# A change to a kernel

A Trainium2 kernel in raw Bass. Each change is traced through the code before it is run; then its result is given, and at the end why.

## The inputs

From the reference program:

~~~python
D_MODEL = 1024
BATCH = 1
SEQ = 256
DEPTH = 1
EPS = 1e-5
HYENA_WIDTH = D_MODEL // 2
SHORT_CONV = 3
FILTER_EMB_DIM = 17
FILTER_BANDS = (FILTER_EMB_DIM - 1) // 2
FILTER_HIDDEN = 64
DECAY_TARGET = 1e-2
FAST_DECAY_PCT = 0.3
SLOW_DECAY_PCT = 1.5
ATTN_HEADS = 4
ATTN_HEAD_DIM = 64
ATTN_V_DIM = 2 * ATTN_HEAD_DIM
ATTN_WIDTH = ATTN_HEADS * ATTN_V_DIM
Q_BLOCK = 128
N_BRANCHES = 2
IN_COLS = 3 * HYENA_WIDTH + 3 * ATTN_WIDTH + N_BRANCHES * D_MODEL
N_EXPERTS = 32
TOP_K = 4
D_EXPERT = D_MODEL
SWIGLU_LIMIT = 7.0
SWIGLU_ALPHA = 1.702
EXPERT_BLOCK = 256
kernel_name = "hybrid_hyena_diffattn_moe_adaln"
~~~

The reference program's inputs, by name, type and shape:

~~~text
x: float32 [1, 256, 1024]
c: float32 [1, 1024]
w_ada: float32 [1, 1024, 6144]
b_ada: float32 [1, 6144]
norm_mix_g: float32 [1, 1024]
w_in: float32 [1, 1024, 5120]
b_in: float32 [1, 5120]
hy_conv_w: float32 [1, 3, 1536]
hy_conv_b: float32 [1, 1536]
filt_w1: float32 [1, 17, 64]
filt_b1: float32 [1, 64]
filt_w2: float32 [1, 64, 64]
filt_b2: float32 [1, 64]
filt_w3: float32 [1, 64, 64]
filt_b3: float32 [1, 64]
filt_w4: float32 [1, 64, 1024]
filt_freq: float32 [1, 64]
hy_d_skip: float32 [1, 512]
lambda_qk: float32 [1, 4, 64]
attn_subln_g: float32 [1, 128]
w_hy_out: float32 [1, 512, 1024]
w_attn_out: float32 [1, 512, 1024]
w_mix_out: float32 [1, 1024, 1024]
norm_ffn_g: float32 [1, 1024]
w_router: float32 [1, 1024, 32]
b_router: float32 [1, 32]
w_gate_up: float32 [1, 32, 1024, 2048]
b_gate_up: float32 [1, 32, 2048]
w_down: float32 [1, 32, 1024, 1024]
b_down: float32 [1, 32, 1024]
final_norm_g: float32 [1024]
~~~

## The kernel

This version passes the check below. Parts that the changes do not touch are left out, as marked.

~~~python
import math
from contextlib import ExitStack
import concourse.bass as bass
from concourse import mybir
F32 = mybir.dt.float32
I32 = mybir.dt.int32
U32 = mybir.dt.uint32
ALU = mybir.AluOpType
ACT = mybir.ActivationFunctionType
AX = mybir.AxisListType
P = 128
D = 1024
L = 256
TT = L // P
KD = D // P
# ... lines 16 to 18 left out
E = 32
# ... lines 20 to 24 left out
EPS = 1e-5
# ... lines 26 to 34 left out
TABW = _at
TAB1 = TAB["tri"][0]
C_C, C_BHY, C_BQ, C_BK, C_BG, C_W, C_CB, C_DS, C_SG, C_F, C_BA, C_GM, C_ROW = \
# ... lines 38 to 41 left out
def host_tables():
# ... lines 43 to 45 left out
    ang = 2.0 * np.pi * np.outer(t, f) / (2 * L)
# ... lines 47 to 57 left out
    tab = np.zeros((P, TABW), np.float32)
# ... lines 59 to 69 left out
    dist = np.abs(np.arange(L)[:, None] - np.arange(L)[None, :]).reshape(TT, P, L)
# ... lines 71 to 102 left out
def build(nc, a, out):
    with ExitStack() as ctx:
# ... lines 105 to 119 left out
        ps = ctx.enter_context(nc.psum_tensor("ps", [P, 8, 512], F32))
        def at(name, off=0, words=None):
            o, w = regions[name]
            words = w - off if words is None else words
            assert off + words <= w, name
            return arena[:, o + off:o + off + words]
        def tab(name):
            o, w = TAB[name]
            return at("tab", o, w)
# ... lines 129 to 131 left out
        ident, tri, iota, ones, lane = tab("ident"), tab("tri"), tab("iota"), tab("ones"), tab("lane32")
        dist = tab("dist").rearrange("p (q k) -> p q k", q=TT)
# ... lines 134 to 140 left out
        hT = at("ht").rearrange("p (k t) -> p k t", k=KD)
# ... lines 142 to 154 left out
        kA = at("kf", 0, 1024).rearrange("p (f c) -> p f c", f=2)
        kN = at("kf", 1024, 512)
        kB = at("kf", 1536, 1024).rearrange("p (f c) -> p f c", f=2)
# ... lines 158 to 173 left out
        wr_scaled = at("cs").rearrange("p (k e) -> p k e", k=KD)
# ... lines 175 to 186 left out
        ss, rs, ss4, fin_pre, root = tiny(2), tiny(2), tiny(4), tiny(2), tiny(2)
        lamcol, lam2, negm, sums, rinv, rlam = tiny(1), tiny(2), tiny(4), tiny(4), tiny(4), tiny(2)
        oss, ors, nwt = tiny(4), tiny(4), tiny(8)
        log = tiny(64).rearrange("p (t e) -> p t e", t=TT)
# ... lines 191 to 208 left out
        pos_k = at("g1b", 0, 256).rearrange("p (k t e) -> p k t e", k=TOPK, t=TT)
        rank = tiny(64).rearrange("p (t e) -> p t e", t=TT)
        wrk2 = tiny(64).rearrange("p (t e) -> p t e", t=TT)
        cntT2 = at("cs", 0, 128)
# ... lines 213 to 219 stand in the diff
        Wt = at("ht", 1280, 256).rearrange("p (t s) -> p t s", t=TT)
        Wtmp = at("ht", 1536, 256).rearrange("p (t s) -> p t s", t=TT)
        Pw = at("ht", 1792, 256).rearrange("p (t q) -> p t q", t=TT)
        actT = tab("dist").rearrange("p (j s) -> p j s", j=4)
        actT2 = at("actT2").rearrange("p (j s) -> p j s", j=4)
        u_sb, s_sb, g_sb = at("kf", 2024, 512), at("g1b", 0, 512), at("g1b", 512, 512)
# ... lines 226 to 230 left out
        hid = at("qm", 0, 256)
        ang, turns = at("kt", 0, 256), at("kt", 256, 256)
        def col(c, p0=0, p1=P):
            return prmT[p0:p1, c:c + 1]
        def sem(name):
            return ctx.enter_context(nc.semaphore(name))
# ... lines 237 to 243 stand in the diff
            s_ps s_sb negm_rdy exp_done a_rdy aT_ps aT_sb o_ps o_sq on_rdy oT_ps oT_sb
            rb_ps rb_sb pj_ps pj_sb gat_rdy mix_ps x1_rdy out0_done x1_sq  x1T_ps bc_sb x1T_dve x1T_act exc_sb
# ... lines 246 to 252 stand in the diff
        s_last = [sem(f"last_down_in{c}") for c in range(4)]
        pj_bank = (0, 1, 4, 5)
        class Steps:
# ... lines 256 to 264 left out
        def sig(eng, ins, name, value):
            ins.then_inc(S[name], 1)
            eng.wait_ge(S[name], value)
# ... lines 268 to 319 left out
        fgB = slots[fixed_slot[1]][:, 0:D]
# ... lines 321 to 323 left out
        def _(sp):
# ... lines 325 to 341 left out
            for n, b in enumerate(blocks):
# ... lines 343 to 353 left out
                if n in tables:
                    dst, src, name = tables[n]
                    sp.dma_start(dst, src).then_inc(S[name], 16)
            def gate_up(place_, expert, j):
                dst, landed, _ = place_
                src = w_gu[expert, j] if isinstance(expert, int) else w_gu[bass.ds(expert, 1), j]\
                    .rearrange("o p n -> p (o n)")
                sp.dma_start(dst, src).then_inc(landed, 16)
            def down(place_, expert, c):
                dst, landed, _ = place_
                src = w_dn[expert, c] if isinstance(expert, int) else w_dn[bass.ds(expert, 1), c]\
                    .rearrange("o p n -> p (o n)")
                sp.dma_start(dst, src).then_inc(landed, 16)
# ... lines 367 to 407 left out
            def looped_pair(p, e_a, e_b):
                sp.wait_ge(S["loop_y"], p)
# ... lines 410 to 426 left out
            sp.wait_ge(S["half_used"], 1)
            sp.dma_start(first_again[:, 0:2048], w_dn[1, 1][:, 0:2048]).then_inc(S["half_in"], 16)
# ... lines 429 to 439 left out
            sp.wait_ge(S["fin_rdy"], 1)
            sp.dma_start(out[0, P:2 * P, 512:1024], fin[:, 1, 512:1024]).then_inc(S["out_done"], 16)
            sp.wait_ge(S["fin_act"], 1)
            sp.dma_start(out[0, 0:P, 0:512], fin[:, 0, 0:512]).then_inc(S["out_done"], 16)
            sp.wait_ge(S["fin_rdy"], 2)
# ... lines 445 to 448 left out
        def _(pool):
            pool.wait_ge(S["filt_sb"], TT)
# ... lines 451 to 454 left out
        def _(pe):
            mm = pe.matmul
            def bank(b, n=512, o=0):
                return ps[:, b, o:o + n]
            def front_in(b):
                pe.wait_ge(s_front[where[b] % 6], front_count(b))
# ... lines 461 to 467 stand in the diff
                n = where[("ada", 0, j)]
                for kk in range(2):
                    if j == 3 and kk == 0:
# ... lines 471 to 474 left out
                    for q in range(4):
                        last = mm(ps[32 * q:32 * q + 32, b, :], cs[:, k, :], w[:, kk, q * 512:(q + 1) * 512],
                                  start=(k == 0), stop=(k == KD - 1))
                last.then_inc(S["ada_used"], 1)
            def ada_sum(g, b):
                pe.wait_ge(S["weighted"], 4 * g)
                for q in range(4):
                    last = mm(ps[32 * q:32 * q + 32, b, :], ones[:, 0:32], ada_total[:, q * 512:(q + 1) * 512],
                              start=True, stop=True)
                last.then_inc(S["ada_used"], 1)
            def ada_cols(g, b):
                for j in range(4):
                    last = pe.transpose(bank(b, 128, j * 128), adr[g][:, j * P:(j + 1) * P], ident)
                return last
            turned_in = (1, 2, 4, 5)
            def rows_turned(ks):
                for k in ks:
                    for t in range(TT):
                        last = pe.transpose(bank(turned_in[k // 2], 128, (k % 2) * 256 + t * 128), xn[:, t, k * P:(k + 1) * P],
                                            ident)
# ... lines 495 to 504 stand in the diff
                    mm(bank(4 + 2 * s + t), hid[0:64, t * P:(t + 1) * P], w4[0:64, s * HW:(s + 1) * HW],
                       start=True, stop=True).then_inc(S["f4_ps"], 1)
            pe.wait_ge(S["tab_in"], 16)
# ... lines 508 to 510 left out
            pe.wait_ge(S["filt_sb"], 1)
            rows_turned((4, 5))
            pe.wait_ge(S["filt_sb"], 2)
            rows_turned((6, 7)).then_inc(S["xT_ps"], 1)
            ada_first(3, 3)
            def spectrum(b, f0, taps):
                for t in range(TT):
                    last = mm(bank(b), dft[:, t, f0:f0 + P], taps[:, t, :], start=(t == 0), stop=(t == TT - 1))
# ... lines 519 to 524 left out
            def unit(n):
                blk, half = n // 2, n % 2
# ... lines 527 to 538 left out
                if blk == 5:
                    for k in range(KD):
                        last = mm(bank(b), hT[:, k, half * P:(half + 1) * P], w[:, k, :],
                                  start=(k == 0), stop=(k == KD - 1))
                else:
                    for c in range(2):
                        cc = 2 * half + c
                        for k in range(KD):
# ... lines 547 to 550 left out
                            last = mm(bank(b, 256, c * 256), w[:, k, cc * P:(cc + 1) * P], hT[:, k, :],
# ... lines 552 to 569 left out
            for t in range(TT):
                for c in range(CT):
                    last = pe.transpose(bank(3 + t, 128, c * 128), vT[:, c, t * P:(t + 1) * P], ident)
# ... lines 573 to 585 left out
            def scores(m):
                if m:
                    pe.wait_ge(S["s_sb"], 2 * m)
                for j in (2 * m, 2 * m + 1):
                    t, h = j // HEADS, j % HEADS
                    for c in range(2):
                        half = slice(64 * c, 64 * c + 64)
# ... lines 593 to 662 left out
            def heads_turned(t):
                pe.wait_ge(S["on_rdy"], t + 1)
                for h in range(HEADS):
                    last = pe.transpose(bank(3, 128, h * 128), on[:, h * P:(h + 1) * P], ident)
                last.then_inc(S["oT_ps"], 1)
            def project(i, src, w, o):
                for k in range(CT):
                    last = mm(bank(pj_bank[i % 4], 256, o), w[:, k, i * P:(i + 1) * P], src[:, k, :],
# ... lines 671 to 687 left out
            def mixed(t, c0, n, k):
                w = mix[0][:, k, c0:c0 + n] if k < 4 else mix[1][:, c0 // 512, k - 4, c0 % 512:c0 % 512 + n]
                return mm(bank(7 if c0 == 768 else 2 * t + c0 // 512, n), merged[:, k, t * P:(t + 1) * P], w,
# ... lines 691 to 708 left out
            turned_bank = ((4, 5), (6, 5))
            def residual_turned(t, ks):
                for k in ks:
                    last = pe.transpose(bank(turned_bank[t][k // 4], 128, (k % 4) * 128), x1[:, t, k * P:(k + 1) * P], ident)
# ... lines 713 to 721 stand in the diff
                last = mixed(1, 512, 256, k)
            last.then_inc(S["mix_ps"], 1)
            pe.wait_ge(S["x1_rdy"], 3)
            residual_turned(1, range(4)).then_inc(S["x1T_ps"], 1)
            for k in range(4, KD):
                last = mixed(1, 768, 256, k)
            last.then_inc(S["mix_ps"], 1)
            pe.wait_ge(S["rb_sb"], 2)
            pe.wait_ge(S["x1T_dve"], 1)
            router(0, range(4))
# ... lines 732 to 742 stand in the diff
                for h in range(2):
                    for b in range(2):
                        mm(ps[64 * h:64 * h + 64, 4 + b, :], mask[E * b:E * b + E, s, :],
                           sel_bias[E * b:E * b + E, h * 512:(h + 1) * 512], start=True, stop=False)
            def ranks(o, m):
                n = m.shape[2]
                mm(bank(1, 2 * n, o), tri, m.rearrange("p t e -> p (t e)"), start=True, stop=False, skip_group_check=True)
                return mm(bank(1, n, o + n), ones, m[:, 0, :], start=False, stop=True, skip_group_check=True)
# ... lines 751 to 755 left out
            def gather0(t, c):
                for k in (2 * c, 2 * c + 1):
                    last = mm(bank(7 - c % 2, 128, (c // 2) * 256 + (k % 2) * 128), xn[:, t, k * P:(k + 1) * P], Sel[:, t, :],
                              start=(t == 0 and k % 2 == 0), stop=(t == 1), skip_group_check=True)
                return last
            def counts():
                pe.wait_ge(S["m_rdy"], 1)
                ranks(64, M)
                mm(bank(1, 32, 192), ones, M[:, 0, :], start=True, stop=False)
                mm(bank(1, 32, 192), ones, M[:, 1, :], start=False, stop=True)
                for t in range(TT):
                    last = mm(ps[0:32, 1, 256:384], M[:, t, :], ones, start=(t == 0), stop=(t == TT - 1))
                last.then_inc(S["cnt_ps"], 1)
            def expert_sums():
                pe.wait_ge(S["cnt_sb"], 2)
                mm(bank(1, 48, 384), cntT2[0:E, :], tri[0:E, 0:48], start=True, stop=True).then_inc(S["ex_ps"], 1)
            def gather(p):
                pe.wait_ge(S["sel_rdy"], p + 1)
                for half in range(2):
                    b = 7 - half
                    if half and isinstance(p, int) and p == 1:
                        pe.wait_ge(S["gt_sb"], 1)
                    for kk in range(4):
                        k = 4 * half + kk
                        for t in range(TT):
                            last = mm(bank(b, 128, kk * 128), xn[:, t, k * P:(k + 1) * P], Sel[:, t, :],
                                      start=(t == 0), stop=(t == TT - 1))
                    last.then_inc(S["ga_done"], 1)
            def gate_up_block(p, s, j):
# ... lines 785 to 787 left out
                for kk in range(2):
                    k = 2 * j + kk
                    for b in range(2):
                        for h in range(2):
                            o = kk * 2048 + b * 1024 + h * 512
                            last = mm(ps[64 * h:64 * h + 64, 4 + b, :], hTp[:, k, s * 64:(s + 1) * 64],
                                      w[:, o:o + 512], start=False, stop=(k == KD - 1))
                    if first and kk == 0:
                        last.then_inc(S["half_used"], 1)
# ... lines 797 to 801 left out
            def act_transpose():
                for j in range(4):
                    last = pe.transpose(bank(7, 128, j * 128), act_o[:, j * P:(j + 1) * P], ident)
# ... lines 805 to 874 left out
            def down_b(p):
# ... lines 876 to 882 left out
                if isinstance(p, int) and p == 0:
                    pe.wait_ge(S["half_in"], 16)
# ... lines 885 to 931 left out
            pe.wait_ge(S["loop_y"], n_pairs)
            scattered(0, 0, True).then_inc(S["sc_part"], 1)
            pe.wait_ge(S["y_rdy"], n_pairs * 2)
            for t, h in ((0, 1), (1, 0), (1, 1)):
                scattered(t, h, True).then_inc(S["sc_part"], 1)
        @block.scalar
        def _(act):
            A = nc.scalar.activation
            step = Steps(act, S["act_step"])
# ... lines 941 to 944 left out
                    o = g * 2048 + q * 512
                    act.dma_start(adr[g][32 * q:32 * q + 32, :], a["b_ada"][0, o:o + 512].partition_broadcast(32))\
                        .then_inc(S["ada_in"], 16)
# ... lines 948 to 955 stand in the diff
            sine(1)
            sine(2)
            sine(3)
            act.wait_ge(S["mc_sb"], 1)
            act.wait_ge(S["xT_ps"], 1)
            for k in range(KD // 2, KD):
                A(hT[:, k, :], ps[:, k // 2 + 2, (k % 2) * 256:(k % 2) * 256 + 256], ACT.Identity,
                  scale=modc[:, 0, 2 + k // 4, k % 4:k % 4 + 1], bias=modc[:, 0, k // 4, k % 4:k % 4 + 1])\
                    .then_inc(S["h1_act"], 1)
            act.wait_ge(S["kA_ps"], 1)
            step(A(kA[:, 0, :], ps[:, 6, :], ACT.Copy))
            step(A(kN, ps[:, 6, :], ACT.Copy))
            sig(act, A(kA[:, 1, :], ps[:, 7, :], ACT.Copy), "kA_sb", 1)
# ... lines 969 to 977 left out
            for b in range(2):
                act.dma_start(sel_bias[E * b:E * b + E, :], a["b_gate_up"][0, :, D * b:D * (b + 1)]).then_inc(S["gub_in"], 16)
            act.dma_start(at("br"), a["b_router"][0].partition_broadcast(P)).then_inc(S["br_in"], 16)
            def evacuate(n):
                act.wait_ge(S["u_ps"], n + 1)
                for c in range(2):
                    src = ps[:, n % 3, c * 256:(c + 1) * 256]
                    i = 2 * n + c
                    if n < 6:
                        last = A(uraw[:, i, 1:257], src, ACT.Identity, bias=col(C_BHY + i))
                    elif n < 8:
                        h = i - 12
                        last = A(qT[:, h, :], src, ACT.Identity, bias=col(C_BQ + h))
                    elif n < 10:
                        last = A(kT[:, i - 16, :], src, ACT.Identity, bias=col(C_BK + i - 16))
                    else:
                        last = A(gate_hy[:, i - 24, :], src, ACT.Sigmoid, bias=col(C_BG + i - 24))
# ... lines 995 to 998 left out
            for t in range(TT):
                act.wait_ge(S["vt_ps"], t + 1)
                A(vtc[:, t, :], ps[:, 3 + t, :], ACT.Copy).then_inc(S["vt_sb"], 1)
            act.wait_ge(S["lam_a"], 1)
            sig(act, A(lam2, lam2, ACT.Exp), "lam_e", 1)
            for n in range(12, 16):
                evacuate(n)
            def every_partition(dst, g, q):
                for r in range(4):
                    last = A(dst[32 * r:32 * r + 32, :], adr[g][32 * q:32 * q + 32, :], ACT.Copy)
# ... lines 1009 to 1013 left out
            for j in range(2 * HEADS):
                act.wait_ge(S["negm_rdy"], j + 1)
                for c in range(2):
                    last = A(sc[j % 2][:, c, :], sc[j % 2][:, c, :], ACT.Exp, scale=0.125,
                             bias=negm[:, 2 * (j % 2) + c:2 * (j % 2) + c + 1],
# ... lines 1019 to 1023 left out
                if j % 2:
# ... lines 1025 to 1028 left out
                    for c in range(2):
                        last = A(gate_at[2 * m + c], ps[:, m % 3, c * 256:(c + 1) * 256], ACT.Identity,
                                 bias=col(C_BG + 8 + 2 * m + c))
                    last.then_inc(S["u_sb"], 1)
                if j in (4, 7):
# ... lines 1034 to 1037 left out
                    A(at("bv"), ps[:, 6 + t, :], ACT.Square).then_inc(S["o_sq"], 1)
            for n, g in enumerate((at("uc", 2048, 1024), at("ur", 2048, 1024))):
                act.wait_ge(S["u_sb"], 16 + 2 * n)
                A(g, g, ACT.Sigmoid).then_inc(S["gat_rdy"], 1)
# ... lines 1042 to 1046 left out
            def row_squares(t, h, ready):
                act.wait_ge(S["x1_rdy"], ready)
                if 2 * t + h:
                    act.wait_ge(S["x1_sq"], 2 * t + h)
# ... lines 1051 to 1065 stand in the diff
                    k = 4 * n + c
                    last = A(hTp[:, k, :], ps[:, 7, (2 * n + c) * P:(2 * n + c + 1) * P], ACT.Identity, scale=gs2(k), bias=sh2(k))
                last.then_inc(S["ga0_act"], 1)
            act.wait_ge(S["top_rdy"], 1)
            A(gexp, gexp, ACT.Exp).then_inc(S["top_exp"], 1)
            def sigmoid(i):
                act.wait_ge(S["g_rdy"], i + 1)
                A(s_sb, g_sb, ACT.Sigmoid, scale=1.702).then_inc(S["sig_rdy"], 1)
            def act_copy(i, dst=actT):
                act.wait_ge(S["tr_done"], i + 1)
                A(dst.rearrange("p j s -> p (j s)"), ps[:, 7, :], ACT.Copy).then_inc(S["actT_rdy"], 1)
            def gathered_half(p, half):
                act.wait_ge(S["ga_done"], p * 2 + (half + 3))
                for kk in range(4):
                    k = 4 * half + kk
                    last = A(hTp[:, k, :], ps[:, 7 - half, kk * P:(kk + 1) * P], ACT.Identity,
                             scale=gs2(k), bias=sh2(k))
                last.then_inc(S["ga_sb"], 1)
            def gathered(p):
                for half in range(2):
                    gathered_half(p, half)
            def pair_of(p):
# ... lines 1088 to 1090 left out
                if isinstance(p, int) and p == 0:
                    act.wait_ge(S["gt_ps"], 1)
                    A(GT[64:64 + E, :], ps[0:E, 6, 0:256], ACT.Copy).then_inc(S["gt_sb"], 1)
# ... lines 1094 to 1107 left out
                looped_pair(p)
            A(root[:, 0:1], ones[:, 0:1], ACT.Sqrt)
            for t in range(TT):
                for h in range(2):
# ... lines 1112 to 1121 stand in the diff
                    .then_inc(S["fin_act"], 1)
            act.wait_ge(S["fin_act"], 2)
            act.dma_start(out[0, 0:P, 512:1024], fin[:, 0, 512:1024]).then_inc(S["out0_done"], 16)
        @block.vector
        def _(v):
            V = nc.vector
            step = Steps(v, S["dve_step"])
            def rstd1(dst, src, n, done=None):
                m, t = nwt[:, 0:1], nwt[:, 4:5]
                step(V.tensor_scalar(m, src, -0.5 / n, -0.5 * EPS, ALU.mult, ALU.add))
                step(V.tensor_scalar(dst.bitcast(I32), m.bitcast(I32), -0.5, float(0x5F3759DF - 1077936128), ALU.mult, ALU.add))
                for n in range(3):
                    step(V.scalar_tensor_tensor(t, dst, m, dst, ALU.mult, ALU.mult))
                    last = V.scalar_tensor_tensor(dst, t, 1.5, dst, ALU.add, ALU.mult)
                    if n < 2 or done is None:
                        step(last)
                if done is not None:
                    last.then_inc(done, 1)
            def rstd_start(dst, src, n):
                w = dst.shape[1]
                m = nwt[:, 0:w]
                step(V.tensor_scalar(m, src, 1.0 / n, EPS, ALU.mult, ALU.add))
                step(V.tensor_scalar(dst.bitcast(I32), m.bitcast(I32), -0.5, float(0x5F3759DF), ALU.mult, ALU.add))
            def rstd_round(dst, done=None):
                w = dst.shape[1]
                m, t = nwt[:, 0:w], nwt[:, 4:4 + w]
                step(V.scalar_tensor_tensor(t, dst, -0.5, dst, ALU.mult, ALU.mult))
                step(V.tensor_tensor(t, t, m, ALU.mult))
                last = V.scalar_tensor_tensor(dst, t, 1.5, dst, ALU.add, ALU.mult)
                if done is None:
                    step(last)
                else:
                    last.then_inc(done, 1)
            def rstd(dst, src, n, done=None):
                rstd_start(dst, src, n)
                rstd_round(dst)
                rstd_round(dst)
                rstd_round(dst, done)
            def angle(n, src):
                step(V.tensor_scalar(ang[0:64, :], src, col(C_F + n - 1, 0, 64), col(C_F + 3, 0, 64), ALU.add, ALU.mult))
                magic = 1.5 * 2.0 ** 23
                step(V.tensor_scalar(turns[0:64, :], ang[0:64, :], 1.0 / TWO_PI, magic, ALU.mult, ALU.add))
                step(V.tensor_scalar(turns[0:64, :], turns[0:64, :], -magic, None, ALU.add))
# ... lines 1165 to 1171 stand in the diff
            v.wait_ge(S["sig_c"], 1)
            cb = at("on", 0, 8)
            step(V.tensor_tensor(cb, at("cs", 0, 8), prmT[:, C_C:C_C + 8], ALU.mult))
# ... lines 1175 to 1186 stand in the diff
            for t in range(TT):
                v.wait_ge(S["f4_ps"], 2 * t + 2)
                step(V.tensor_tensor(kminus[:, t, :], ps[:, 4 + t, :], decay[:, t, :], ALU.mult))
                if t == 0:
# ... lines 1191 to 1194 left out
                sig(v, V.tensor_tensor(kminus[:, t, :], kminus[:, t, :], kback, ALU.subtract), "filt_sb", t + 1)
            def ada_rows(g, b, gains):
                v.wait_ge(S["ada_used"], 4 + g)
                v.wait_ge(S["ada_in"], 16 * 8)
                sig(v, V.tensor_tensor(adr[g], ps[:, b, :], adr[g], ALU.add), f"ada{g}_sb", 1)
                if gains is not None:
                    r = slice(gains, gains + 64)
                    v.wait_ge(S["gain_in"], 16 * 2)
                    sig(v, V.scalar_tensor_tensor(adr[g][r, :], adr[g][r, :], 1.0, gain[r, :], ALU.add, ALU.mult),
                        f"ada{g}_sb", 2)
            def ada_columns(g, b):
                v.wait_ge(S["mc_ps"], g + 1)
                src = ps[:, b, :].rearrange("p (j q r) -> p q j r", j=4, q=4)[:, :, :, 0]
                sig(v, V.tensor_copy(modc[:, g, :, :], src), "mc_sb", g + 1)
# ... lines 1209 to 1213 left out
            sig(v, V.scalar_tensor_tensor(modc[:, 0, 2:4, :], modc[:, 0, 2:4, :], 1.0,
# ... lines 1215 to 1217 left out
            for k in range(KD // 2):
                V.tensor_scalar(hT[:, k, :], ps[:, 1 + k // 2, (k % 2) * 256:(k % 2) * 256 + 256], modc[:, 0, 2, k:k + 1],
                                modc[:, 0, 0, k:k + 1], ALU.mult, ALU.add).then_inc(S["h1_sb"], 1)
            v.wait_ge(S["tab_in"], 16)
            step(V.tensor_copy(ef[:, 0:E], tab("item")[:, 0:E]))
# ... lines 1223 to 1228 left out
            sig(v, V.tensor_reduce(lam2, lprod, AX.X, ALU.add), "lam_a", 1)
# ... lines 1230 to 1236 left out
            sig(v, V.tensor_copy(kB[:, 1, :], ps[:, 7, :]), "kf_done", 1)
            def weigh_pair(g, pair):
                for j in (2 * pair, 2 * pair + 1):
# ... lines 1240 to 1242 left out
                    for kk in range(2):
# ... lines 1244 to 1246 left out
                        else:
                            ins = V.scalar_tensor_tensor(ada_total, w[:, kk, :], c, ada_total, ALU.mult, ALU.add)
                        if kk:
                            sig(v, ins, "weighted", 4 * (g - 1) + j + 1)
# ... lines 1251 to 1284 left out
            def logits(j):
                t, h = j // HEADS, j % HEADS
                s = sc[j % 2]
                v.wait_ge(S["s_ps"], 2 * (j // 2) + 2)
                d = dist[:, t, :].unsqueeze(1).to_broadcast([P, 2, L])
                sig(v, V.scalar_tensor_tensor(s, d, -8.0 * SLOPES[h], ps[:, 4:6, (j % 2) * 256:(j % 2) * 256 + 256],
                                              ALU.mult, ALU.add), "s_sb", j + 1)
                m = negm[:, 2 * (j % 2):2 * (j % 2) + 2]
                step(V.tensor_reduce(m, s, AX.X, ALU.max))
                V.tensor_scalar(m, m, -0.125, None, ALU.mult).then_inc(S["negm_rdy"], 1)
            def difference(j):
# ... lines 1296 to 1302 left out
                sig(v, V.scalar_tensor_tensor(ab[j % 2], s[:, 0, :], rinv[:, o:o + 1], s[:, 1, :], ALU.mult, ALU.add),
# ... lines 1304 to 1323 left out
            logits(0)
            logits(1)
# ... lines 1326 to 1330 left out
            sig(v, V.tensor_tensor(y_hyT, x0T, vT, ALU.mult), "yhy_rdy", 1)
# ... lines 1332 to 1334 left out
            for j in range(1, 2 * HEADS):
                if j + 1 < 2 * HEADS:
                    logits(j + 1)
# ... lines 1338 to 1341 left out
                if j == 1:
# ... lines 1343 to 1345 left out
                    sig(v, V.tensor_tensor(at("br"), at("br"), ps[:, 2, 0:E], ALU.add), "rb_sb", 1)
                    sig(v, V.tensor_tensor(wr_scaled, wr, gs_cols, ALU.mult), "rb_sb", 2)
                elif j == 5:
                    head_squares(0)
                    rstd_start(ors, oss, P)
                    rstd_round(ors)
                elif j == 6:
                    rstd_round(ors)
                    rstd_round(ors)
            head_turned(0)
            head_squares(1)
            rstd(ors, oss, P)
# ... lines 1358 to 1360 left out
            for i in range(KD):
# ... lines 1362 to 1366 left out
                sig(v, V.tensor_tensor(merged[:, i, :], mt[:, 0:256], mt[:, 256:512], ALU.add), "pj_sb", i + 1)
            v.wait_ge(S["bc_sb"], 2)
            def rows_of(p):
                src = ohI[:, bass.ds(p * 2, 2)] if not isinstance(p, int) else ohI[:, 2 * p:2 * p + 2]
                V.tensor_copy(mask, src.unsqueeze(2).to_broadcast([P, 2, SLOTS])).then_inc(S["mask_rdy"], 1)
            def residual(t, c0, n, ready, count):
                v.wait_ge(S["mix_ps"], ready)
# ... lines 1374 to 1398 stand in the diff
            for t in range(TT):
                step(V.max_index(where8[:, t, :].bitcast(U32), top8[:, t, :], log[:, t, :]))
            step(V.tensor_copy(which, where8[:, :, 0:TOPK].rearrange("p t k -> p k t").bitcast(U32)))
# ... lines 1402 to 1404 left out
            sig(v, V.tensor_reduce(M01, oh01.rearrange("p k t e -> p t e k"), AX.X, ALU.add), "m01_rdy", 1)
            step(V.tensor_tensor(mrs, M01, rs.unsqueeze(2).to_broadcast([P, TT, 2]), ALU.mult))
# ... lines 1407 to 1409 left out
            for t in range(TT):
                for e in range(2):
# ... lines 1412 to 1415 left out
                    else:
                        v.wait_ge(S["dve_step"], step.n)
                        last.then_inc(S["sel_rdy" if t else "sel0_rdy"], 1)
            sig(v, V.tensor_reduce(M, oh.rearrange("p k t e -> p t e k"), AX.X, ALU.add), "m_rdy", 1)
            topv = top8[:, :, 0:TOPK].rearrange("p t k -> p k t")
            sig(v, V.tensor_tensor(gexp, topv, topv[:, 0, :].unsqueeze(1).to_broadcast([P, TOPK, TT]), ALU.subtract),
# ... lines 1422 to 1431 left out
            def blocks_beyond(dst, cnt, tmp, signal=None):
                step(V.tensor_scalar(dst, cnt, 64.0, None, ALU.is_gt))
                for n, edge in enumerate((128.0, 192.0)):
                    step(V.tensor_scalar(tmp, cnt, edge, None, ALU.is_gt))
                    ins = V.tensor_tensor(dst, dst, tmp, ALU.add)
                    sig(v, ins, signal, n + 1) if signal else step(ins)
# ... lines 1438 to 1441 left out
            def positions():
                step(V.tensor_tensor(inc, exc[:, 0:E], nov, ALU.add))
                step(V.tensor_tensor(tmpe, exc[:, 0:E], tab("item")[:, 0:E], ALU.subtract))
# ... lines 1445 to 1448 left out
                step(V.tensor_tensor(wrk, wrk, wide(tab("item")[:, 0:E]), ALU.add))
# ... lines 1450 to 1453 left out
            def activate(i, done, st):
                v.wait_ge(S["consumed"], done)
                sig(v, V.tensor_scalar(g_sb, ps[:, 4, :], 7.0, None, ALU.min), "g_rdy", i + 1)
# ... lines 1457 to 1460 left out
            def select(st):
                for k in range(TOPK):
                    for t in range(TT):
# ... lines 1464 to 1466 left out
                        else:
                            ins = V.scalar_tensor_tensor(Sel[:, t, :], iota, s, Sel[:, t, :], ALU.is_equal, ALU.add)
# ... lines 1469 to 1487 left out
            def y_copy(done, s, out_bank=6, first_half=None):
                v.wait_ge(S["consumed"], done)
# ... lines 1490 to 1508 left out
            def expert_weights():
                for k in range(TOPK):
# ... lines 1511 to 1513 left out
                    else:
                        step(V.tensor_tensor(wrk, oh[:, k, :, :], g2, ALU.mult))
                        sig(v, V.tensor_tensor(G, G, wrk, ALU.add), "g_all", k + 1)
            def item_tables():
                step(V.tensor_tensor(cmpI, inc.unsqueeze(1).to_broadcast([P, EXTRA, E]),
                                     tab("item")[:, 0:EXTRA].unsqueeze(2).to_broadcast([P, EXTRA, E]), ALU.is_le))
# ... lines 1520 to 1523 left out
                step(V.tensor_scalar(tmpe[:, 0:8], tab("odd"), exc[:, 40:41], None, ALU.is_le))
                step(V.tensor_reduce(pairs_f[:, 0:1], tmpe[:, 0:8], AX.X, ALU.add))
                step(V.tensor_scalar(pairs_f[:, 0:1], pairs_f[:, 0:1], float(E // 2), None, ALU.add))
                sig(v, V.tensor_copy(table_i[0:1, 0:ITEMS], ef[0:1, :]), "tables", 1)
                for n in range(1, 3):
                    step(V.tensor_scalar(pairs_f[:, n:n + 1], pairs_f[:, 0:1], -float(n), None, ALU.add))
                sig(v, V.tensor_copy(table_i[0:1, 48:51], pairs_f[0:1, 0:3]), "tables", 2)
            def down_bias_scaled():
                v.wait_ge(S["bc_sb"], 4)
                v.wait_ge(S["bd_in"], 16)
                sig(v, V.tensor_tensor(b_down[64:64 + E, :], b_down[64:64 + E, :], gate2B[64:64 + E, :], ALU.mult), "bd_sb", 1)
            def pair_of(p, st):
# ... lines 1536 to 1538 left out
                else:
                    y_copy(used(p, 0), 1, 6, "loop_y")
# ... lines 1541 to 1549 left out
                y_copy(used(p, B0), 0, 6, "loop_y" if isinstance(p, int) else None)
# ... lines 1551 to 1556 left out
            def looped_pair(p, st):
# ... lines 1558 to 1569 left out
                y_copy(used(p, PAIR), 1, 5, "loop_y")
# ... lines 1571 to 1573 left out
            with v.Fori(1, FIXED) as p:
                st = Steps(v, S["dve_loop"], p * PER - PER)
# ... lines 1576 to 1580 left out
            with v.Fori(FIXED, n_pairs) as p:
                st = Steps(v, S["dve_loop"], p * PER - PER)
                looped_pair(p, st)
                assert st.n == PER, (st.n, PER)
            v.wait_ge(S["fg_in"], 16)
            def scaled_by_g(t, h):
# ... lines 1587 to 1605 stand in the diff
            V.tensor_scalar(fin[:, 1, 0:512], fin[:, 1, 0:512], rs[:, 1:2], None, ALU.mult).then_inc(S["fin_rdy"], 1)
def kernel(**inputs):
    import numpy as np
    import concourse.bacc as bacc
# ... lines 1610 to 1616 left out
    for name, v in given.items():
        if name == "w_gate_up":
            v = v[0].reshape(E, 4, 2, P, 2 * FE).transpose(0, 1, 3, 2, 4).reshape(E, 4, P, 4 * FE)
        elif name == "w_down":
            v = v[0].reshape(E, 2, 4, P, D).transpose(0, 1, 3, 2, 4).reshape(E, 2, P, 4 * D)
# ... lines 1622 to 1630 left out
    out = nc.dram_tensor("out_0", (1, L, D), F32, kind="ExternalOutput").ap()
# ... lines 1632 to 1634 left out
~~~

## The check

Each version is built for the chip and then run in the instruction-level simulator with its race detector on. The run must end, and the outputs must be finite and agree with the reference within bounds. A version can fail by a data race, a semaphore race, a deadlock, NaN or inf, wrong values, a read of memory that it has not written, or a refusal by the build. The simulator fills memory that was never written with NaN and refuses most reads of bytes that still belong to an earlier tile. The race detector takes semaphore waits and drains, with what follows from them, as order. Queue order serves between TensorE's matmuls and transposes, except in the row-tile case below; on another engine it does not order a compute instruction's write after an earlier compute instruction's read, whatever the distance. It also counts as data races, when nothing orders them, two engines on one PSUM bank and 32-partition quadrant, reads included; two matmuls from different row tiles of one tiling mode into one bank and quadrant; and two Pool instructions in which different Q7 cores both read or both write the same 16 partitions, the cores being counted from each operand's start partition. A wait on an engine's compute instruction covers its earlier compute instructions. Most reads of SBUF or PSUM bytes last written under another tensor's name are refused, padding included.

## Change 1, to the kernel above

~~~diff
--- before.py
+++ after.py
@@ -213,7 +213,7 @@
         mrs = tiny(4).rearrange("p (t e) -> p t e", t=TT)
         M01 = tiny(4).rearrange("p (t e) -> p t e", t=TT)
         oh01 = at("g1b", 256, 16).rearrange("p (k t e) -> p k t e", k=TOPK, t=TT)
-        mixed_gate, squares = tab("dist"), at("kf", 2024, 512)
+        mixed_gate, squares, router_parts = tab("dist"), at("kf", 2024, 512), at("kf", 2024, 256)
         GT = oh_words
         hTp = at("ht", 0, 1024).rearrange("p (k s) -> p k s", k=KD)
         Sel = at("ht", 1024, 256).rearrange("p (t s) -> p t s", t=TT)
@@ -237,7 +237,7 @@
         names = """tab_in late_in x_in prm_in filt_in w4_in ada_half in_half decay_in dft_in inv_in ada_in lam_in bv_in br_in wr_in gain_in
             gub_in bd_in fg_in out_done bd_sb
             pad_zero sig_c silu_c
-            f1_ps f2_ps f3_ps f4_ps ang_1 ang_2 ang_3 hid_1 hid_2 hid_3 filt_sb
+            f1_ps f2_ps f3_ps f4_ps ang hid filt_sb
             weighted x_sq xn_rdy xT_ps ada_used ada0_sb ada1_sb ada2_sb mc_ps
             mc_sb h1_sb h1_act kA_ps kN_ps kB_ps kA_sb kf_done
             u_ps u_sb v_sb vT_rdy vt_ps vt_sb V_ps Y_rdy yT_ps yhy_rdy lam_a lam_e
@@ -246,7 +246,7 @@
             log_ps top_rdy top_exp m_rdy rank_ps cnt_ps cnt_sb ex_ps g_all gt_ps gt_sb tables sel0_rdy m01_rdy ga0_act ga0_dve
             consumed tr_done sc_done ga_done pt_done
             g_rdy sig_rdy act_rdy actT_rdy y_rdy ga_sb pt_sb sel_rdy wt_rdy mask_rdy
-            sc_part fin_sq fin_pre fin_root fin_rs fin_act fin_rdy loop_y dve_step act_step dve_loop half_used half_in""".split()
+            sc_part rt_ps rt_sb fin_sq half_mean rooted fin_rs fin_act fin_rdy loop_y dve_step act_step dve_loop half_used half_in""".split()
         S = {n: sem(n) for n in names}
         s_front = [sem(f"front_in{j}") for j in range(6)]
         s_slot = [sem(f"slot_in{k}") for k in range(11)]
@@ -461,7 +461,7 @@
                 return block_view(b)
             pe.wait_ge(S["filt_in"], 16)
             mm(ps[0:64, 0, 0:256], w1[0:17, :], zT[0:17, :], start=True, stop=True).then_inc(S["f1_ps"], 1)
-            pe.wait_ge(S["hid_1"], 1)
+            pe.wait_ge(S["hid"], 1)
             mm(ps[0:64, 1, 0:256], w2[0:64, :], hid[0:64, :], start=True, stop=True).then_inc(S["f2_ps"], 1)
             def ada_first(b, j):
                 w = block_view(("ada", 0, j))
@@ -495,10 +495,10 @@
                 return last
             pe.wait_ge(S["silu_c"], 1)
             ada_first(3, 0)
-            pe.wait_ge(S["hid_2"], 1)
+            pe.wait_ge(S["hid"], 2)
             mm(ps[0:64, 2, 0:256], w3[0:64, :], hid[0:64, :], start=True, stop=True).then_inc(S["f3_ps"], 1)
             ada_first(3, 1)
-            pe.wait_ge(S["hid_3"], 1)
+            pe.wait_ge(S["hid"], 3)
             pe.wait_ge(S["w4_in"], 16)
             for t in range(TT):
                 for s in range(2):
@@ -713,9 +713,14 @@
                 return last
             def router(t, ks):
                 for k in ks:
-                    last = mm(bank(0, E, E * t), hT[:, k, t * P:(t + 1) * P], wr_scaled[:, k, :],
-                              start=(k == 0), stop=(k == KD - 1))
+                    g = 32 * (k % 4)
+                    last = mm(ps[g:g + 32, 0, t * P:(t + 1) * P], wr_scaled[:, k, :], hT[:, k, t * P:(t + 1) * P],
+                              start=(k < 4), stop=(k >= 4))
                 return last
+            def logits(t):
+                pe.wait_ge(S["rt_sb"], t + 1)
+                mm(ps[:, 1, 256 + E * t:256 + E * t + E], router_parts[:, t * P:(t + 1) * P], tab("quad"),
+                   start=True, stop=True).then_inc(S["log_ps"], 1)
             pe.wait_ge(S["x1_rdy"], 2)
             residual_turned(0, range(KD)).then_inc(S["x1T_ps"], 1)
             for k in range(4, KD):
@@ -732,11 +737,13 @@
             pe.wait_ge(S["x1_rdy"], 5)
             pe.wait_ge(S["x1T_act"], 1)
             residual_turned(1, range(4, KD)).then_inc(S["x1T_ps"], 1)
-            router(0, range(4, KD)).then_inc(S["log_ps"], 1)
+            router(0, range(4, KD)).then_inc(S["rt_ps"], 1)
             pe.wait_ge(S["x1T_dve"], 2)
             router(1, range(4))
-            pe.wait_ge(S["x1T_act"], 2)
-            router(1, range(4, KD)).then_inc(S["log_ps"], 1)
+            pe.wait_ge(S["x1T_dve"], 3)
+            router(1, range(4, KD)).then_inc(S["rt_ps"], 1)
+            logits(0)
+            logits(1)
             def add_x1(t, h):
                 mm(bank(2 * t + h), ident, x1[:, t, h * 512:(h + 1) * 512], start=True, stop=False, skip_group_check=True)
             def biases(s):
@@ -948,8 +955,8 @@
             act.wait_ge(S["prm_in"], 16)
             sig(act, A(at("cs", 0, 8), prmT[:, C_C:C_C + 8], ACT.Sigmoid), "sig_c", 1)
             def sine(n):
-                act.wait_ge(S[f"ang_{n}"], 1)
-                A(hid[0:64, :], ang[0:64, :], ACT.Sin).then_inc(S[f"hid_{n}"], 1)
+                act.wait_ge(S["ang"], n)
+                A(hid[0:64, :], ang[0:64, :], ACT.Sin).then_inc(S["hid"], 1)
             act.wait_ge(S["x_in"], 16)
             for t in range(TT):
                 A(xn[:, t, :], x[:, t, :], ACT.Square, accum_out=ss[:, t:t + 1]).then_inc(S["x_sq"], 1)
@@ -1051,15 +1058,25 @@
                 A(squares, x1[:, t, 512 * h:512 * (h + 1)], ACT.Square,
                   accum_out=ss4[:, 2 * t + h:2 * t + h + 1]).then_inc(S["x1_sq"], 1)
             def columns_in(t, half):
-                act.wait_ge(S["x1T_ps"], 1 + t + half * t)
+                act.wait_ge(S["x1T_ps"], 1)
                 A(hT[:, 4 * half:4 * half + 4, t * P:(t + 1) * P],
                   ps[:, 5, :].rearrange("p (k t) -> p k t", k=4), ACT.Copy).then_inc(S["x1T_act"], 1)
+            def row_root(t):
+                act.wait_ge(S["half_mean"], t + 1)
+                act.wait_ge(S["x1_sq"], 2 + 2 * t)
+                A(root[:, t:t + 1], ss4[:, 2 * t + 1:2 * t + 2], ACT.Sqrt, scale=1.0 / D, bias=fin_pre[:, t:t + 1])\
+                    .then_inc(S["rooted"], 1)
+            step(A(root[:, 0:1], ones[:, 0:1], ACT.Sqrt))
             row_squares(0, 0, 1)
             row_squares(0, 1, 2)
             columns_in(0, 1)
             row_squares(1, 0, 3)
+            row_root(0)
             row_squares(1, 1, 5)
-            columns_in(1, 1)
+            row_root(1)
+            for t in range(TT):
+                act.wait_ge(S["rt_ps"], t + 1)
+                A(router_parts[:, t * P:(t + 1) * P], ps[:, 0, t * P:(t + 1) * P], ACT.Copy).then_inc(S["rt_sb"], 1)
             for n in range(2):
                 act.wait_ge(S["ga_done"], 2 * n + 1)
                 for c in range(2):
@@ -1112,10 +1129,10 @@
                     act.wait_ge(S["sc_part"], 2 * t + h + 1)
                     A(junk[:, 512 * (2 * t + h):512 * (2 * t + h + 1)], ps[:, 2 * t + h, :], ACT.Square,
                       accum_out=ss4[:, 2 * t + h:2 * t + h + 1]).then_inc(S["fin_sq"], 1)
-                act.wait_ge(S["fin_pre"], t + 1)
+                act.wait_ge(S["half_mean"], TT + t + 1)
                 act.wait_ge(S["fin_sq"], 2 * t + 2)
                 A(root[:, t:t + 1], ss4[:, 2 * t + 1:2 * t + 2], ACT.Sqrt, scale=1.0 / D, bias=fin_pre[:, t:t + 1])\
-                    .then_inc(S["fin_root"], 1)
+                    .then_inc(S["rooted"], 1)
             act.wait_ge(S["fin_rs"], 1)
             for h in range(2):
                 A(fin[:, 0, 512 * h:512 * (h + 1)], fin[:, 0, 512 * h:512 * (h + 1)], ACT.Copy, scale=rs[:, 0:1])\
@@ -1165,7 +1182,7 @@
                 for part in (6.28125, 0.0019350051879882812, 3.019915981956753e-07):
                     step(V.scalar_tensor_tensor(ang[0:64, :], turns[0:64, :], -part, ang[0:64, :], ALU.mult, ALU.add))
                 pi = 3.1415925
-                V.tensor_scalar(ang[0:64, :], ang[0:64, :], pi, -pi, ALU.min, ALU.max).then_inc(S[f"ang_{n}"], 1)
+                V.tensor_scalar(ang[0:64, :], ang[0:64, :], pi, -pi, ALU.min, ALU.max).then_inc(S["ang"], 1)
             v.wait_ge(S["prm_in"], 16)
             v.wait_ge(S["f1_ps"], 1)
             angle(1, ps[0:64, 0, 0:256])
@@ -1175,12 +1192,12 @@
             sig(v, V.tensor_copy(cs, cb.unsqueeze(2).to_broadcast([P, KD, 32])), "silu_c", 1)
             v.wait_ge(S["x_sq"], TT)
             rstd(rs, ss, D)
-            v.wait_ge(S["hid_1"], 1)
+            v.wait_ge(S["hid"], 1)
             v.wait_ge(S["f2_ps"], 1)
             angle(2, ps[0:64, 1, 0:256])
             step(V.tensor_scalar(xn[:, 0, :], x[:, 0, :], rs[:, 0:1], None, ALU.mult))
             V.tensor_scalar(xn[:, 1, :], x[:, 1, :], rs[:, 1:2], None, ALU.mult).then_inc(S["xn_rdy"], 1)
-            v.wait_ge(S["hid_2"], 1)
+            v.wait_ge(S["hid"], 2)
             v.wait_ge(S["f3_ps"], 1)
             angle(3, ps[0:64, 2, 0:256])
             v.wait_ge(S["decay_in"], 16)
@@ -1374,25 +1391,35 @@
                 b = 7 if c0 == 768 else 2 * t + c0 // 512
                 step(V.tensor_tensor(mixed_gate[:, 0:n], ps[:, b, 0:n], gate1B[:, c0:c0 + n], ALU.mult))
                 sig(v, V.tensor_tensor(x1[:, t, c0:c0 + n], x[:, t, c0:c0 + n], mixed_gate[:, 0:n], ALU.add), "x1_rdy", count)
-            def columns_in(t, ready):
+            def columns_in(t, half, ready):
                 v.wait_ge(S["x1T_ps"], ready)
-                V.tensor_copy(hT[:, 0:4, t * P:(t + 1) * P], ps[:, 4 + 2 * t, :].rearrange("p (k t) -> p k t", k=4))\
-                    .then_inc(S["x1T_dve"], 1)
+                src = ps[:, 5 if half else 4 + 2 * t, :].rearrange("p (k t) -> p k t", k=4)
+                V.tensor_copy(hT[:, 4 * half:4 * half + 4, t * P:(t + 1) * P], src).then_inc(S["x1T_dve"], 1)
+            def first_half_mean(t, squared, n):
+                v.wait_ge(S[squared], 2 * t + 1)
+                sig(v, V.tensor_scalar(fin_pre[:, t:t + 1], ss4[:, 2 * t:2 * t + 1], 1.0 / D, EPS, ALU.mult, ALU.add), "half_mean", n)
+            def rstd_from_root(squared, roots, done=None):
+                v.wait_ge(S[squared], 4)
+                step(V.scalar_tensor_tensor(nwt[:, 0:2], ss4.rearrange("p (t h) -> p t h", t=TT)[:, :, 1], 1.0 / D, fin_pre,
+                                            ALU.mult, ALU.add))
+                v.wait_ge(S["rooted"], roots)
+                step(V.reciprocal(rs, root))
+                rstd_round(rs, done)
             rows_of(0)
             residual(0, 0, 512, 2, 1)
             residual(0, 512, 512, 2, 2)
             residual(1, 0, 512, 3, 3)
-            columns_in(0, 1)
+            columns_in(0, 0, 1)
+            first_half_mean(0, "x1_sq", 1)
             residual(1, 512, 256, 4, 4)
-            columns_in(1, 2)
+            columns_in(1, 0, 2)
+            first_half_mean(1, "x1_sq", 2)
             residual(1, 768, 256, 5, 5)
-            v.wait_ge(S["x1_sq"], 2 * TT)
-            row_halves = ss4.rearrange("p (t h) -> p t h", t=TT)
-            step(V.tensor_tensor(ss, row_halves[:, :, 0], row_halves[:, :, 1], ALU.add))
-            rstd(rs, ss, D)
+            columns_in(1, 1, 3)
+            rstd_from_root("x1_sq", 2)
             for t in range(TT):
                 v.wait_ge(S["log_ps"], TT)
-                step(V.scalar_tensor_tensor(log[:, t, :], ps[:, 0, E * t:E * t + E], rs[:, t:t + 1], at("br"),
+                step(V.scalar_tensor_tensor(log[:, t, :], ps[:, 1, 256 + E * t:256 + E * t + E], rs[:, t:t + 1], at("br"),
                                             ALU.mult, ALU.add))
             for t in range(TT):
                 step(V.max(top8[:, t, :], log[:, t, :]))
@@ -1587,19 +1614,12 @@
                 v.wait_ge(S["fin_sq"], 2 * t + h + 1)
                 step(V.tensor_tensor(fin[:, t, 512 * h:512 * (h + 1)], ps[:, 2 * t + h, :], fgB[:, 512 * h:512 * (h + 1)],
                                      ALU.mult))
-            def first_half_mean(t):
-                v.wait_ge(S["fin_sq"], 2 * t + 1)
-                sig(v, V.tensor_scalar(fin_pre[:, t:t + 1], ss4[:, 2 * t:2 * t + 1], 1.0 / D, EPS, ALU.mult, ALU.add), "fin_pre", t + 1)
-            first_half_mean(0)
+            first_half_mean(0, "fin_sq", 3)
             scaled_by_g(0, 0)
             scaled_by_g(0, 1)
-            first_half_mean(1)
+            first_half_mean(1, "fin_sq", 4)
             scaled_by_g(1, 0)
-            v.wait_ge(S["fin_sq"], 4)
-            step(V.scalar_tensor_tensor(nwt[:, 0:2], ss4.rearrange("p (t h) -> p t h", t=TT)[:, :, 1], 1.0 / D, fin_pre, ALU.mult, ALU.add))
-            v.wait_ge(S["fin_root"], 2)
-            step(V.reciprocal(rs, root))
-            rstd_round(rs, S["fin_rs"])
+            rstd_from_root("fin_sq", 4, S["fin_rs"])
             v.wait_ge(S["fin_rs"], 1)
             V.scalar_tensor_tensor(fin[:, 1, 512:1024], ps[:, 3, :], rs[:, 1:2], fgB[:, 512:1024], ALU.mult, ALU.mult)\
                 .then_inc(S["fin_rdy"], 1)
~~~

### Trace

1. The diff, in order.
- `router_parts` is added at `at("kf", 2024, 256)`, the first half of `squares`.
- `ang_1..3` and `hid_1..3` become the counting semaphores `ang` and `hid`. `rt_ps`, `rt_sb`, `half_mean` and `rooted` are added, and `fin_pre` and `fin_root` go.
- PE waits on `hid` at 1, 2 and 3.
- `router` now writes `ps[g:g+32, 0, t*P:(t+1)*P]`, g = 32*(k%4). A new `logits(t)` writes bank 1, words 256+32t, from `router_parts` and `tab("quad")`.
- The PE tail increments `rt_ps` twice, waits `x1T_dve` 3 and calls `logits(0)` and `logits(1)`.
- `sine` uses the counts.
- ACT drops `columns_in(1, 1)`, gains `row_root`, and copies bank 0 into `router_parts`.
- The final ACT norm uses `half_mean` 3 and 4, and `rooted`.
- DVE's angle, columns, half means and `rstd_from_root` are changed. The logits are read from bank 1, and the final norm uses the shared helpers.

2. Can the merged counts `ang` and `hid` be met early? DVE does angle(1), then waits `hid` 1 before angle(2), and `hid` 2 before angle(3). ACT increments `hid` only after `ang` n. The chain is ang 1, hid 1, ang 2, hid 2, ang 3, hid 3, with one engine incrementing each. PE's `hid` 1 wait precedes f2, its `hid` 2 wait precedes f3, and angle(2) and angle(3) need `f2_ps` and `f3_ps`. The order is a chain, so this closes.

3. Router shapes. The stationary operand `wr_scaled[:, k, :]` is 128 by 32, the moving `hT[:, k, t*P:(t+1)*P]` is 128 by 128, and the output is 32 partitions by 128 columns. k = 0 and 4 go to quadrant 0, 1 and 5 to quadrant 1, 2 and 6 to quadrant 2, 3 and 7 to quadrant 3. The start partitions 0, 32, 64 and 96 are legal column tiles, and every matmul uses all 128 rows, so no two row tiles meet.

4. Do the start flags lose a sum? For t = 0, k = 0..3 start and k = 4..7 add. For t = 1, k = 0 clears the bits of bank 0 in quadrant 0, but t = 0 there was finished by k = 4. The Trainium skill's PSUM page says that start clears bits and not data. Values of t = 0 stay in words 0 to 127. Closed.

5. Transposed columns. `residual_turned(0, range(KD))` puts k 4..7 in bank 5. ACT `columns_in(0, 1)` reads it and raises `x1T_act` to 1. PE waits for that before `residual_turned(1, range(4, KD))` writes bank 5 and raises `x1T_ps` to 3. DVE `columns_in(1, 1, 3)` waits `x1T_ps` 3, reads bank 5 and raises `x1T_dve` to 3. PE waits 3 before the last router call. The transfer from ACT to DVE is ordered.

6. Half means and roots. ACT squares half (0,0) after `x1_rdy` 1. DVE waits `x1_sq` 1, writes `fin_pre[:, 0]`, and raises `half_mean` to 1. `row_root(0)` waits that and `x1_sq` 2. For t = 1 DVE waits `x1_sq` 3 and raises `half_mean` to 2, and `row_root(1)` waits 2 and `x1_sq` 4. DVE's `x1_sq` 3 needs ACT past `row_root(0)`, whose `half_mean` 1 was raised earlier. There is no cycle. `rooted` reaches 2 here and 4 at the end, matching the two `rstd_from_root` calls.

7. `rstd_from_root` values: m = ss4[:, second]/D + fin_pre, which is mean square plus EPS; rs = 1/sqrt(m); one Newton round gives rs*(1.5 - 0.5*rs*rs*m). That agrees with the inverse root. The initial write to `root[:, 0:1]` goes through `step`, which is followed by later ACT work on the same bytes in a waited order.

8. `router_parts` overlays `squares`. ACT's last square is (1,1), and `row_root(1)` waits `x1_sq` 4 before the first copy. The overlay is ordered, and both names are views of one arena.

9. Who holds bank 0 when ACT copies t = 0? The PE lines run:
`router(0, range(4, KD)).then_inc(S["rt_ps"], 1)`, `pe.wait_ge(S["x1T_dve"], 2)`, `router(1, range(4))`, `pe.wait_ge(S["x1T_dve"], 3)`, `router(1, range(4, KD)).then_inc(S["rt_ps"], 1)`.
ACT runs `act.wait_ge(S["rt_ps"], t + 1)`, then a Copy of `ps[:, 0, t * P:(t + 1) * P]`. At t = 0 the wait is for 1, and the read covers words 0 to 127 on all four quadrants.
The router(1) matmuls write words 128 to 255 of the same bank, also on all four quadrants.

10. Does any wait place that read before or after those writes? For the read to follow them ACT would need `rt_ps` 2, or a DVE count raised after them. Its preceding waits are `x1_rdy` 5, `half_mean` 2 and `x1_sq` 4. None of them comes from router(1). For the writes to follow the read PE would need `rt_sb` 1. PE first waits on `rt_sb` in `logits(0)`, after all of router(1). Its `x1T_dve` 2 and 3 come from DVE copies, which depend on `x1T_ps`, `x1_rdy` and `x1_sq` 3, and never on `rt_sb`. Both directions are open.

11. Does disjointness of columns excuse it? The PSUM page states that a TensorE write and a ScalarE read on one bank and quadrant collide even at different columns. The check counts such a pair as a data race. The earlier code read bank 0 only after `v.wait_ge(S["log_ps"], TT)`, with TT = 2, when both router groups had ended; the new copy for t = 0 waits for just one.

12. Remaining places. The t = 1 copy waits `rt_ps` 2, after all bank 0 writes. `logits(0)` writes bank 1 after `rt_sb` 1, and DVE reads bank 1 only at `log_ps` 2, so that pair is closed. Bank 1's earlier residual was read before `x1_rdy` 2, which PE awaits. Later bank 0 writes follow `rt_sb` 2. `tab("quad")` lies in the left-out table lines, so its contents and width cannot be checked here.

13. Weighing: the counters, overlay and root arithmetic hold. The ACT read of bank 0 for t = 0 against the router(1) matmuls is unordered on every schedule, and occurs before any output is compared. The unseen `quad` table is a minor doubt. The forecast is a data race reported as a PSUM bank conflict on bank 0 between TensorE and ScalarE.

Verdict before the run: it fails with a data race (chance of passing: 5 in 100).

### Result

The version failed with a data race.

~~~text
PsumBankConflict: PSUM bank conflict (core 0): Activation READ(ps) and the earlier PE WRITE(ps) both use PSUM bank 0, partitions 0-31, and nothing orders them: the earlier instruction is PE instruction #614 and engine Activation is only synchronized with PE instructions through #613.
Prior Instruction I-1408 :  PE Matmult wait:S[x1T_dve]>=2 out=[dt.float32@ps_set+128:[[4096, 32], [1, 128]]] in=[dt.float32@arena_set+43672:[[56914, 128], [1, 128]], dt.float32@arena_set+54930:[[56914, 128], [1, 32]]] start_tensor_calc=True stop_tensor_calc=False tile_size=(128, 32) tile_position=(0, 0) 
Current Instruction I-4232 : ACT Activation wait:S[rt_ps]>=1 out=[dt.float32@arena_set+36864:[[56914, 128], [1, 128]]] in=[dt.float32@ps_set:[[4096, 128], [1, 128]], 0, 1, 0] func=ActivationFunctionType.Copy  update:S[rt_sb]++1
~~~

## Trying a fix

Steps 9 to 11 found this fault: Activation I-4232, released by `rt_ps` 1, is ordered only through PE #613, while #614 (I-1408) writes bank 0 from word 128. The repair must place both copies after `router(1)`; waiting for `TT` does so without moving data.

~~~diff
--- before.py
+++ after.py
@@ -1076,5 +1076,5 @@
             row_root(1)
             for t in range(TT):
-                act.wait_ge(S["rt_ps"], t + 1)
+                act.wait_ge(S["rt_ps"], TT)
                 A(router_parts[:, t * P:(t + 1) * P], ps[:, 0, t * P:(t + 1) * P], ACT.Copy).then_inc(S["rt_sb"], 1)
             for n in range(2):
~~~

With `rt_ps` 2 awaited, every router write of bank 0 precedes both copies, and PE issues nothing further before `rt_sb` 1 except waiting. No cycle arises: `rt_ps` 2 needs `x1T_dve` 3, which needs only `x1_sq` 3, raised earlier by ACT. The remaining risk is the unseen contents of `quad` and left-out users of bank 1, which the first fault may have hidden. Chance of passing: 88 in 100.

The patched version passed the check.

The run confirms that the wait for `TT` cures the fault; the patched version was not run on a chip. It gives up the overlap of the t = 0 copy with `router(1)`. "The repair must place both copies after `router(1)`" is too strong: a PE wait on `rt_sb` 1 before `router(1)` could also order the pair. "needs only `x1_sq` 3" omits `x1T_ps` 3 and `x1_rdy` 5.

## Why change 1 failed

Two engines may not touch one PSUM bank and quadrant unordered, even at different columns: the check's text counts by bank and quadrant, and the Trainium skill's PSUM page names disjoint columns too. Before the change, DVE's wait for both router groups protected the read.

The fault is also real on hardware where the accesses overlap: the PSUM page reports error status 1004 and mostly wrong data in colliding reads. This kernel was not run on a chip.

The trace in hindsight. The forecast was right, and by the reported cause. Steps 9 to 11 decided it.

Step 6 is false in "DVE's `x1_sq` 3 needs ACT past `row_root(0)`". `row_squares(1, 0, 3)` raises `x1_sq` to 3 and is issued before `row_root(0)`. The step's conclusion of no cycle still holds.

Step 7 named only `step`, whose body is left out, for the waited order of the first `root` write; ACT's printed wait for `x1_sq` 2 in `row_root(0)` orders it too.

The doubt about `tab("quad")` in steps 12 and 13 is settled for the simulator, since the patched version uses the same table and passed.

To carry over. When an evacuation that waited for all matmul groups is split into one copy per group, check whether the next group writes a PSUM bank and quadrant that the copy reads before any wait on the copy. Disjoint columns of one bank and quadrant do not separate two engines.
